# A change to a kernel

A Trainium2 kernel in Tile. Each change is traced through the code before it is run; then its result is given, and at the end why.

## The inputs

From the reference program:

~~~python
D_MODEL = 1024
BATCH = 1
SEQ = 1024
DEPTH = 2
N_A_LAYERS = DEPTH // 2
N_B_LAYERS = DEPTH - N_A_LAYERS
GLA_HEADS = 4
GLA_DK = D_MODEL // 2
GLA_DV = D_MODEL
GLA_HK = GLA_DK // GLA_HEADS
GLA_HV = GLA_DV // GLA_HEADS
GLA_GATE_RANK = 16
GLA_GATE_NORM = 16.0
GLA_CHUNK = 64
DIFF_HEADS = 8
DIFF_HD = D_MODEL // (2 * DIFF_HEADS)
DIFF_VD = 2 * DIFF_HD
DIFF_QK = DIFF_HEADS * 2 * DIFF_HD
DIFF_V = DIFF_HEADS * DIFF_VD
Q_BLOCK = 128
ROPE_THETA = 10000.0
D_FF = 2816
CONV_WIDTH = 3
EPS = 1e-6
kernel_name = 'yoco_gla_diffattn_convffn'
_drawn_inputs = setup_inputs
def setup_inputs(seed: int = 0) -> dict:
    key = jax.random.key(seed)
    ks = jax.random.split(key, 24)
    def nrm(k, shape, scale):
        return jax.random.normal(k, shape, jnp.float32) * scale
    def gain(k, shape):
        return 1.0 + 0.02 * jax.random.normal(k, shape, jnp.float32)
    D = D_MODEL
    return {
        'x': nrm(ks[0], (BATCH, SEQ, D), 1.0),
        'attn_norm_w': gain(ks[1], (DEPTH, D)),
        'ffn_norm_w': gain(ks[2], (DEPTH, D)),
        'gla_w_qkvg': nrm(ks[3], (N_A_LAYERS, D, 2 * GLA_DK + 2 * GLA_DV), D ** -0.5),
        'gla_w_gk1': nrm(ks[4], (N_A_LAYERS, D, GLA_GATE_RANK), D ** -0.5),
        'gla_w_gk2': nrm(ks[5], (N_A_LAYERS, GLA_GATE_RANK, GLA_DK), GLA_GATE_RANK ** -0.5),
        'gla_b_gk': nrm(ks[6], (N_A_LAYERS, GLA_DK), 0.1),
        'gla_onorm_w': gain(ks[7], (N_A_LAYERS, GLA_HV)),
        'gla_w_o': nrm(ks[8], (N_A_LAYERS, GLA_DV, D), GLA_DV ** -0.5),
        'kv_norm_w': gain(ks[9], (D,)),
        'w_kv': nrm(ks[10], (D, DIFF_QK + DIFF_V), D ** -0.5),
        'diff_w_q': nrm(ks[11], (N_B_LAYERS, D, DIFF_QK), D ** -0.5),
        'diff_lambda': nrm(ks[12], (N_B_LAYERS, 4, DIFF_HD), 0.1),
        'diff_subln_w': gain(ks[13], (N_B_LAYERS, DIFF_VD)),
        'diff_w_o': nrm(ks[14], (N_B_LAYERS, DIFF_V, D), DIFF_V ** -0.5),
        'ffn_w_in': nrm(ks[15], (DEPTH, D, 2 * D_FF), D ** -0.5),
        'ffn_conv_w': nrm(ks[16], (DEPTH, CONV_WIDTH, 2 * D_FF), CONV_WIDTH ** -0.5),
        'ffn_conv_b': nrm(ks[17], (DEPTH, 2 * D_FF), 0.02),
        'ffn_w_out': nrm(ks[18], (DEPTH, D_FF, D), D_FF ** -0.5),
        'final_norm_w': gain(ks[19], (D,)),
    }
def setup_inputs(seed=0):
    import zlib
    import numpy as np
    out = dict(_drawn_inputs(seed))
    spreads = {}
    factors = {'ffn_norm_w': 2.716,
     'gla_onorm_w': 3.798,
     'kv_norm_w': 3.954,
     'diff_subln_w': 5.78,
     'final_norm_w': 2.83}
    for name, (base, spread) in spreads.items():
        noise = np.random.default_rng([zlib.crc32(name.encode()), seed]).standard_normal(out[name].shape)
        drawn = base * np.exp(spread * noise) if base else spread * noise
        out[name] = __import__('jax').numpy.asarray(drawn.astype(out[name].dtype))
    for name, factor in factors.items():
        out[name] = (out[name] * factor).astype(out[name].dtype)
    return out
~~~

## The kernel

This version passes the check below. Parts that the changes do not touch are left out, as marked.

~~~python
import math
from collections import deque
from contextlib import ExitStack
import concourse.bass as bass
import concourse.tile as tile
from concourse import mybir
from concourse._compat import with_exitstack
F32 = mybir.dt.float32
F32R = mybir.dt.float32r
BF16 = mybir.dt.bfloat16
AF = mybir.ActivationFunctionType
ALU = mybir.AluOpType
AX = mybir.AxisListType
P = 128
S = 1024
D = 1024
ND = D // P
NB = S // P
HALF = 512
EPS = 1e-6
GH, GK, GV, GR = 4, 128, 256, 16
AH, HD, VD = 8, 64, 128
DFF = 2816
NF = DFF // P
NSLOT = 43
LAM_INIT = 0.8 - 0.6 * math.exp(-0.3 * 1)
NEG = -3.0e38
G_ATTN0, G_FFN0, G_FFN1, G_KV, G_ATTN1, G_FINAL = range(6)
@with_exitstack
def trunk(
    ctx: ExitStack,
    tc: tile.TileContext,
    xT: bass.AP,
    gains: bass.AP,
    gk1: bass.AP,
    gk2: bass.AP,
    bgk: bass.AP,
    onorm: bass.AP,
    w_gla: bass.AP,
    w_go: bass.AP,
# ... lines 41 to 43 left out
    w_v: bass.AP,
    w_k: bass.AP,
    w_q: bass.AP,
    lam_p: bass.AP,
    subln: bass.AP,
    w_do: bass.AP,
    cos_t: bass.AP,
    sin_t: bass.AP,
# ... lines 52 to 54 left out
):
    nc = tc.nc
    PE, ACT, DVE, POOL = nc.tensor, nc.scalar, nc.vector, nc.gpsimd
    const = ctx.enter_context(tc.tile_pool(name="const", bufs=1))
    up = ctx.enter_context(tc.tile_pool(name="up", bufs=NSLOT))
    sm = ctx.enter_context(tc.tile_pool(name="sm", bufs=3))
    pp = ctx.enter_context(tc.tile_pool(name="pp", bufs=8, space=bass.MemoryType.PSUM))
    dram = ctx.enter_context(tc.tile_pool(name="dram", bufs=1, space=bass.MemoryType.DRAM))
    count = [0]
    def uid(s):
        count[0] += 1
        return f"{s}_{count[0]}"
    def U(name, dt=F32):
        return up.tile([P, 1026], dt, tag="u", name=uid(name))[:, 0:1024]
    def rawtile(name):
        return up.tile([P, 1024], F32, tag="raw", name=uid(name), bufs=4)
    def PS(name):
        return pp.tile([P, 512], F32, tag="p", name=uid(name))
    def H(hf):
        return slice(hf * HALF, (hf + 1) * HALF)
    def tt(eng, o, a, b, op):
        eng.tensor_tensor(out=o, in0=a, in1=b, op=op)
    def stt(eng, o, a, s, b, op0, op1):
        eng.scalar_tensor_tensor(out=o, in0=a, scalar=s, in1=b, op0=op0, op1=op1)
    def lo_of(eng, lo, x, hi, scale=1.0):
        stt(eng, lo, x, scale, hi.bitcast(F32), ALU.mult, ALU.subtract)
    ctx.enter_context(tc.manual_schedule(engines={PE.engine, ACT.engine, nc.sync.engine}))
    ACT.preload_act_table_set("natural_log_exp_and_others")
    gains_sb = const.tile([P, 6, ND], F32, name="gains_sb")
    nc.sync.dma_start(gains_sb, gains.rearrange("p (g d) -> p g d", g=6))
    ones = const.tile([P, P], F32, name="ones")
    POOL.memset(ones, 1.0)
    nhalf = const.tile([P, NB], F32, name="nhalf")
    POOL.memset(nhalf, -0.5)
    def gain(g, d):
        return gains_sb[:, g, d:d + 1]
    plan = []
    for c in range(1):
        plan.append((gk1, None))
    for hd in range(GH):
        for j in range(6):
            plan.append((w_gla[hd * 6 + j], None))
    for d in range(ND):
        plan.append((w_go[d], None))
    def plan_ffn(l):
        for i in range(NF):
            plan.append((w_in[l, i], None))
            plan.append((w_in[l, NF + i], None))
            if i % 2 == 0 and 2 <= i <= NF - 4:
                plan.append((w_out[l, i - 2], None))
                plan.append((w_out[l, i - 1], None))
        for f in range(NF - 4, NF):
            plan.append((w_out[l, f], None))
    plan_ffn(0)
    for c in range(2):
        for j in range(4):
            plan.append((w_v[c * 4 + j], (G_KV, 2 * j, 2)))
    for h in range(AH):
        plan.append((w_k[h], (G_KV, 0, 8)))
        plan.append((w_q[h], (G_ATTN1, 0, 8)))
    for h in range(AH):
        plan.append((w_do[h], None))
    plan_ffn(1)
    loaded, ready = deque(), deque()
    nxt = [0]
    LOADS = 3
    AHEAD = 2
    def emit_load():
        src, g = plan[nxt[0]]
        nxt[0] += 1
        raw = rawtile("raw")
        nc.sync.dma_start(raw, src)
        loaded.append((raw, g))
    def emit_split(eng=DVE):
        if not loaded:
            emit_load()
        raw, g = loaded.popleft()
        hi = U("wh", F32R)
        lo = U("wl", F32R)
        if g is not None:
            gi, k0, nk = g
            rv = raw.rearrange("p (k n) -> p k n", k=nk)
            gb = gains_sb[:, gi, k0:k0 + nk].unsqueeze(2).broadcast_to([P, nk, 1024 // nk])
            tt(DVE, rv, rv, gb, ALU.mult)
        ACT.activation(hi, raw, AF.Copy)
        if eng is POOL:
            tt(POOL, lo, raw, hi.bitcast(F32), ALU.subtract)
        else:
            lo_of(DVE, lo, raw, hi)
        ready.append((hi, lo))
    def prefetch(n, eng=DVE):
        while len(ready) < n and (loaded or nxt[0] < len(plan)):
            emit_split(eng)
        while nxt[0] < len(plan) and len(loaded) + len(ready) < max(n, LOADS):
            emit_load()
    def take():
        prefetch(1)
        r = ready.popleft()
        prefetch(AHEAD)
        return r
    def proj_half(w, X, hf, ps=None, ks=range(ND)):
        wh, wl = (t.rearrange("p (k n) -> p k n", k=ND) for t in w)
        o = PS("pf") if ps is None else ps
        for k in ks:
            xh, xl = X[k]
            PE.matmul(o, wh[:, k], xh[:, H(hf)], start=(k == 0), stop=False)
            PE.matmul(o, wl[:, k], xh[:, H(hf)], start=False, stop=False)
            PE.matmul(o, wh[:, k], xl[:, H(hf)], start=False, stop=(k == ND - 1))
        return o
    def proj_F(w, X):
        return [proj_half(w, X, hf) for hf in range(2)]
    def rsqrt_small(y, ssq_ps, n, width, eps=None):
        m = sm.tile([P, NB], F32, tag="rs_m", name=uid("rs_m"))[:, 0:width]
        t = sm.tile([P, NB], F32, tag="rs_t", name=uid("rs_t"))[:, 0:width]
        y0 = sm.tile([P, NB], F32, tag="rs_y", name=uid("rs_y"))[:, 0:width]
# ... lines 170 to 176 left out
        DVE.tensor_scalar(out=t, in0=t, scalar1=-0.5, scalar2=1.5, op0=ALU.mult, op1=ALU.add)
        tt(DVE, y, y0, t, ALU.mult)
    def bcast_rows(col8, hf):
        ps = PS("rb")
        for b in range(4):
            c = col8[:, 4 * hf + b:4 * hf + b + 1]
            PE.matmul(ps[:, b * P:(b + 1) * P], c.broadcast_to([P, P]), ident, start=True, stop=True)
        return ps
    def split(x, scale=1.0, eng=DVE):
        xh = U("xh", F32R)
        xl = U("xl", F32R)
        ACT.activation(xh, x, AF.Copy, scale=scale)
        if eng is POOL:
            tt(POOL, xl, x, xh.bitcast(F32), ALU.subtract)
        else:
            lo_of(DVE, xl, x, xh, scale)
        return xh, xl
    class Norm:
        def __init__(self, g=None, want_split=True):
            self.X, self.n, self.g, self.want = [], 0, g, want_split
        def add(self, x):
            d = self.n
            self.n += 1
            if self.want:
                self.X.append(split(x, scale=1.0 if self.g is None else gain(self.g, d)))
            if d == 0:
                self.acc = U("ssq")
                ACT.activation(self.acc, x, AF.Square)
            else:
                sq = U("sq")
                ACT.activation(sq, x, AF.Square)
                tt(POOL if d < ND - 1 else DVE, self.acc, self.acc, sq, ALU.add)
        def finish1(self):
            st = PS("st")
            for b in range(NB):
                PE.matmul(st[:, b:b + 1], self.acc[:, b * P:(b + 1) * P], ones[:, 0:1], start=True, stop=True)
            self.rtok = sm.tile([P, NB], F32, tag="rtok", name=uid("rtok"), bufs=2)
            rsqrt_small(self.rtok, st[:, 0:NB], D, NB)
        def finish2(self):
            self.rbc = U("rbc")
            for hf in range(2):
                DVE.tensor_copy(self.rbc[:, H(hf)], bcast_rows(self.rtok, hf))
    nm = Norm(G_ATTN0)
    for d in range(ND):
        t = U("x")
        nc.sync.dma_start(t, xT[d])
        if d == 0:
            prefetch(1)
        nm.add(t)
    X = nm.X
    tps = proj_F(take(), X)
    ident = const.tile([P, P], F32, name="ident")
    nc.sync.dma_start(ident, ident_t)
    g2raw = U("g2raw")[:, 0:512]
    nc.sync.dma_start(g2raw, gk2)
    g2h = const.tile([P, 512], F32R, name="g2h")
    ACT.activation(g2h, g2raw, AF.Copy)
    lo_of(DVE, g2h[64:96], g2raw[64:96], g2h[64:96])
    bgk_sb = const.tile([P, GH], F32, name="bgk_sb")
    nc.sync.dma_start(bgk_sb, bgk)
    on_bc = const.tile([P, GV], F32, name="on_bc")
    nc.sync.dma_start(on_bc, onorm)
    qscale = GK ** -0.5
    inv = 1.0 / 16.0
    def blocks(t):
        return t.rearrange("p (b t) -> p b t", t=P)
    class Decay:
        def __init__(self, hd):
            self.hd = hd
        def gate(self):
            bias = bgk_sb[:, self.hd:self.hd + 1]
            ab = U("ab")
            self.mn = U("mn")
            for hf in range(2):
                gp = PS("gp")
                PE.matmul(gp, g2h[:, self.hd * P:(self.hd + 1) * P], T[:, H(hf)], start=True, stop=True)
                ACT.activation(ab[:, H(hf)], gp, AF.Abs, bias=bias)
                DVE.tensor_scalar(out=self.mn[:, H(hf)], in0=gp, scalar1=bias, scalar2=0.0, op0=ALU.add, op1=ALU.min)
            ACT.activation(ab, ab, AF.Exp, scale=-1.0)
            ACT.activation(ab, ab, AF.Ln, bias=1.0)
            tt(POOL, self.mn, self.mn, ab, ALU.subtract)
        def scan(self):
            b = self.b = U("b")
            for n in range(NB):
                tk = slice(n * P, (n + 1) * P)
                DVE.tensor_tensor_scan(out=b[:, tk], data0=ones, data1=self.mn[:, tk], initial=0.0,
                                       op0=ALU.mult, op1=ALU.add)
            self.dm = U("dm")
            tt(POOL, blocks(self.dm), blocks(b), blocks(b)[:, :, 63:64].broadcast_to([P, NB, P]), ALU.subtract)
        def exps(self):
            self.ep = U("ep")
            ACT.activation(self.ep, self.dm, AF.Exp, scale=inv)
            ACT.activation(self.dm, self.dm, AF.Exp, scale=-inv)
            ACT.activation(self.b, self.b, AF.Exp, scale=inv)
            self.dec = sm.tile([P, NB], F32, tag="dec", name=uid("dec"), bufs=2)
            DVE.tensor_copy(self.dec, blocks(self.b)[:, :, P - 1])
    class Head:
        def __init__(self, hd):
            self.hd = hd
            self.V = [U("v"), U("v")]
            self.W = [U("wg"), U("wg")]
            self.og, self.a, self.ssq = {}, {}, {}
            self.st = None
        def q(self, hf):
            if hf == 0:
                self.w = take()
                self.qps = []
            self.qps.append(proj_half(self.w, X, hf))
        def q_out(self):
            self.qr = U("qr")
            for hf in range(2):
                tt(DVE, self.qr[:, H(hf)], self.qps[hf], nm.rbc[:, H(hf)], ALU.mult)
        def k(self, hf):
            if hf == 0:
                self.w = take()
                self.kps = []
            else:
                prefetch(3)
            self.kps.append(proj_half(self.w, X, hf))
        def k_out(self):
            self.km = U("kr")
            for hf in range(2):
                tt(DVE, self.km[:, H(hf)], self.kps[hf], nm.rbc[:, H(hf)], ALU.mult)
            del self.kps, self.qps, self.w
        def decayed(self, dk):
            self.dec = dk.dec
            tt(DVE, self.km, self.km, dk.dm, ALU.mult)
            self.qm = U("qm")
            stt(DVE, self.qm, self.qr, qscale, dk.ep, ALU.mult, ALU.mult)
            self.ke = U("ke")
            tt(POOL, blocks(self.ke), blocks(self.km), blocks(dk.ep)[:, :, P - 1:P].broadcast_to([P, NB, P]), ALU.mult)
            stt(DVE, self.qr, self.qr, qscale, dk.b, ALU.mult, ALU.mult)
            self.qi = self.qr
        def vg(self, n):
# ... lines 311 to 328 left out
            sg = sm.tile([P, GV], F32, tag="t256", name=uid("sg"), bufs=6)
# ... lines 330 to 334 left out
        def scores(self, n):
            tk = slice(n * P, (n + 1) * P)
            wk = PS("wk")
            PE.matmul(wk[:, 0:P], self.km[:, tk], self.qm[:, tk], start=True, stop=True)
            if n < NB - 1:
                PE.transpose(wk[:, P:2 * P], self.ke[:, tk], ident)
            sc = sm.tile([P, P], F32, tag="t128", name=uid("sc"), bufs=5)
            ACT.activation(sc, wk[:, 0:P], AF.Copy)
            POOL.affine_select(out=sc, in_=sc, pattern=[[1, P]], compare_op=ALU.is_ge, fill=0.0, base=0,
                               channel_multiplier=-1)
            ket = None
            if n < NB - 1:
                ket = sm.tile([P, P], F32, tag="t128", name=uid("ket"), bufs=5)
                DVE.tensor_copy(ket, wk[:, P:2 * P])
            self.a[n] = sc, ket, wk
        def outputs(self, n):
# ... lines 351 to 362 left out
            if n < NB - 1:
                s = sm.tile([P, GV], F32, tag="t256", name=uid("state"), bufs=6)
# ... lines 365 to 369 left out
            if i == 0:
                self.ssq[j] = sm.tile([P, NB], F32, tag="ossq", name=uid("ossq"), bufs=2)
            junk = sm.tile([P, GV], F32, tag="t256", name=uid("junk"), bufs=6)
# ... lines 373 to 375 left out
        def norm(self, j):
            ro = sm.tile([P, NB], F32, tag="ro", name=uid("ro"), bufs=2)
            rsqrt_small(ro[:, 0:4], self.ssq[j][:, 0:4], GV, 4)
            for i in range(4):
                w = self.W[j][:, i * GV:(i + 1) * GV]
                ACT.activation(w, w, AF.Copy, scale=ro[:, i:i + 1])
        def turn(self, j):
            og = self.og[j] = U("og")
            for e in range(2):
                tp = PS("tp")
                for i in range(4):
                    PE.transpose(tp[:, i * P:(i + 1) * P], self.W[j][:, i * GV + e * P:i * GV + (e + 1) * P], ident)
                DVE.tensor_copy(og[:, H(e)], tp)
    od = [dram.tile([P, 2, S], F32, name=f"od{i}") for i in range(GH - 1)]
    def spill(hd, head, j):
        if hd < GH - 1:
            nc.sync.dma_start(od[hd][:, :, H(j)], head.og.pop(j).rearrange("p (e t) -> p e t", e=2))
    decs = [Decay(hd) for hd in range(GH)]
    hds = [None] * GH
    def begin(hd):
        hds[hd] = Head(hd)
    side = {}
    def after(hd, u, f, *a):
        side.setdefault(12 * hd + u, []).append((f, a))
    def gate_rank():
        tf = U("tf")
        for hf in range(2):
            tt(DVE, tf[:, H(hf)], tps[hf], nm.rbc[:, H(hf)], ALU.mult)
        ACT.activation(T, tf, AF.Copy)
        lo_of(DVE, T[32:64], tf[32:64], T[32:64])
    T = U("T", F32R)
# ... lines 407 to 414 left out
        def call(name, *a, hd=hd):
            getattr(hds[hd], name)(*a)
# ... lines 417 to 431 left out
    def run_side(u):
        for f, a in side.pop(u, ()):
            f(*a)
# ... lines 435 to 445 left out
    h, O = [], []
    nf = Norm(G_FFN0)
# ... lines 448 to 472 left out
        for hf in range(2):
# ... lines 474 to 479 left out
    cv = const.tile([P, 2, 2 * NF, 4], F32, name="cv")
    nc.sync.dma_start(cv, conv.rearrange("p (l f c) -> p l f c", l=2, c=4))
    def ffn(l, nm, nxt_norm):
        X = nm.X
        m = {}
        def conv_tile(f, pt):
            ut = up.tile([P, 1026], F32, tag="u", name=uid("u"))
            POOL.memset(ut[:, 0:2], 0.0)
            c = U("c")
            for hf in range(2):
                s0 = hf * HALF
                tt(DVE, ut[:, 2 + s0:2 + s0 + HALF], pt[hf], nm.rbc[:, H(hf)], ALU.mult)
            ACT.activation(c, ut[:, 2:2 + S], AF.Identity, scale=cv[:, l, f, 2:3], bias=cv[:, l, f, 3:4])
            stt(DVE, c, ut[:, 1:1 + S], cv[:, l, f, 1:2], c, ALU.mult, ALU.add)
            stt(DVE, c, ut[:, 0:S], cv[:, l, f, 0:1], c, ALU.mult, ALU.add)
            return c
        def inp(i):
# ... lines 497 to 514 left out
            m[i] = (mh, ml)
        def out_unit(ws, fs, d, hf):
            o = PS("out")
            wd = slice(d * P, (d + 1) * P)
            for j, f in enumerate(fs):
                wh, wl = ws[j]
                mh, ml = m[f]
                PE.matmul(o, wh[:, wd], mh[:, H(hf)], start=(j == 0), stop=False)
                PE.matmul(o, wl[:, wd], mh[:, H(hf)], start=False, stop=False)
                PE.matmul(o, wh[:, wd], ml[:, H(hf)], start=False, stop=(j == len(fs) - 1))
            tt(DVE, h[d][:, H(hf)], o, h[d][:, H(hf)], ALU.add)
        def outp_final(fs):
# ... lines 527 to 537 left out
            fin.finish2(1)
        def outp(fs, last=False):
            ws = [take() for _ in fs]
            for d in range(ND):
                if last and d == 2:
                    prefetch(4)
                for hf in range(2):
                    out_unit(ws, fs, d, hf)
                if last:
                    nxt_norm.add(h[d])
            for f in fs:
                del m[f]
        for i in range(NF):
            inp(i)
            if i % 2 == 0 and 2 <= i <= NF - 4:
                outp([i - 2, i - 1])
        outp([NF - 4, NF - 3])
        if nxt_norm is None:
            outp_final([NF - 2, NF - 1])
        else:
            outp([NF - 2, NF - 1], last=True)
    nkv = Norm()
    ffn(0, nf, nkv)
    lp = U("lp")[:, 0:4 * HD].rearrange("p (a d) -> p a d", a=4)
    nc.sync.dma_start(lp, lam_p.rearrange("p (a d) -> p a d", a=4))
    sub_sb = const.tile([P, 1], F32, name="sub_sb")
    nc.sync.dma_start(sub_sb, subln)
    maskb = const.tile([P, P], BF16, name="maskb")
    identb = const.tile([P, P], BF16, name="identb")
    DVE.tensor_copy(identb, ident)
    mraw = U("mraw")[:, 0:P]
    nc.sync.dma_start(mraw, maskb_t)
    DVE.tensor_copy(maskb, mraw)
    X = nkv.X
    ls = sm.tile([P, 2], F32, tag="ls", name="ls", bufs=1)
    lj = U("lj")[:, 0:2 * HD].rearrange("p (a d) -> p a d", a=2)
    for j in range(2):
        tt(DVE, lj[:, j], lp[:, 2 * j], lp[:, 2 * j + 1], ALU.mult)
    DVE.tensor_reduce(out=ls, in_=lj, axis=AX.X, op=ALU.add)
    le = sm.tile([P, 2], F32, tag="le", name="le", bufs=1)
    ACT.activation(le, ls, AF.Exp)
    nlam = const.tile([P, 1], F32, name="nlam")
    tt(DVE, nlam, le[:, 1:2], le[:, 0:1], ALU.subtract)
    DVE.tensor_scalar(out=nlam, in0=nlam, scalar1=-LAM_INIT, scalar2=None, op0=ALU.add)
    sub_w = const.tile([P, 1], F32, name="sub_w")
    DVE.tensor_scalar(out=sub_w, in0=sub_sb, scalar1=1.0 - LAM_INIT, scalar2=None, op0=ALU.mult)
    vd = [dram.tile([NB, P, 512], F32, name=f"vd{c}") for c in range(2)]
    kd = [dram.tile([P, S], F32, name=f"kd{i}") for i in range(AH)]
    qd = [dram.tile([P, S], F32, name=f"qd{i}") for i in range(AH)]
    def v_block(c, n, ws):
        vp = PS("vp")
        tk = slice(n * P, (n + 1) * P)
        for k in range(ND):
            xh, xl = X[k]
            wh = ws[k // 2][0][:, H(k % 2)]
            wl = ws[k // 2][1][:, H(k % 2)]
            PE.matmul(vp, xh[:, tk], wh, start=(k == 0), stop=False)
            PE.matmul(vp, xh[:, tk], wl, start=False, stop=False)
            PE.matmul(vp, xl[:, tk], wh, start=False, stop=(k == ND - 1))
        return vp
    def v_out(c, n, vp):
        vt = U("vt")[:, 0:512]
        ACT.activation(vt, vp, AF.Copy, scale=nkv.rtok[:, n:n + 1])
        nc.sync.dma_start(vd[c][n], vt)
    for c in range(2):
        ws = [take() for _ in range(4)]
        pend = []
        for n in range(NB):
            pend.append((c, n, v_block(c, n, ws)))
            if c == 0 and n == 0:
                nkv.finish1()
            if c == 0 and n == 2:
                nkv.finish2()
            if c == 1 or n >= 2:
                while pend:
                    v_out(*pend.pop(0))
    del ws, pend
    cosr = U("cosr")
    sinr = U("sinr")
    nc.sync.dma_start(cosr, cos_t)
    nc.sync.dma_start(sinr, sin_t)
    tt(POOL, cosr, cosr, nkv.rbc, ALU.mult)
    tt(POOL, sinr, sinr, nkv.rbc, ALU.mult)
    def rope_tile(dst, sc):
        w = take()
        xsb = U("xsb")
        y = U("y")
        for hf, ps in enumerate(proj_F(w, X)):
            ACT.activation(xsb[:, H(hf)], ps, AF.Copy, scale=sc)
            stt(DVE, y[:, H(hf)], ps, sc, cosr[:, H(hf)], ALU.mult, ALU.mult)
        xw = U("xw")
        for q in range(4):
            t = q ^ 1
            nc.sync.dma_start(xw[q * 32:(q + 1) * 32], xsb[t * 32:(t + 1) * 32])
        tt(POOL, xw, xw, sinr, ALU.mult)
        tt(DVE, y, y, xw, ALU.add)
        nc.sync.dma_start(dst, y)
    class Attn:
        def __init__(self, hh):
            self.KS, self.QH, self.QL = [], [], []
            self.p, self.ah, self.al = {}, {}, {}
            self.hh, self.raw = hh, deque()
        def load(self, j):
            r = rawtile("st")
            if j < 4:
                src = (kd if j % 2 == 0 else qd)[self.hh][(j // 2) * HD:(j // 2 + 1) * HD]
                nc.sync.dma_start(r[0:HD], src)
                nc.sync.dma_start(r[HD:P], src)
            else:
                e = (self.hh % 4) * VD
                nc.sync.dma_start(r.rearrange("p (b e) -> p b e", e=VD),
                                  vd[self.hh // 4].rearrange("b p e -> p b e")[:, :, e:e + VD])
            self.raw.append(r)
        def stack(self, j, eng=POOL):
            r = self.raw.popleft()
            hi = U("sh", F32R)
            ACT.activation(hi, r, AF.Copy)
            if j in (0, 2):
                tt(eng, hi[HD:P], r[HD:P], hi[HD:P].bitcast(F32), ALU.subtract)
                self.KS.append(hi)
                return
            lo = U("sl", F32R)
            tt(eng, lo, r, hi.bitcast(F32), ALU.subtract)
            if j == 4:
                self.vh, self.vl = hi, lo
            else:
                self.QH.append(hi)
                self.QL.append(lo)
        def begin(self):
            self.osb = U("osb")
            self.ss = sm.tile([P, NB], F32, tag="ss", name=uid("ss"), bufs=2)
            self.s2 = sm.tile([P, NB], F32, tag="s2", name=uid("s2"), bufs=2)
        def scores(self, i):
            L = (i + 1) * P
            qs = slice(i * P, (i + 1) * P)
            nch = 2 if L > HALF else 1
            mx = sm.tile([P, 2, 2], F32, tag="mx", name=uid("mx"))
            sums = sm.tile([P, 2, 2], F32, tag="sums", name=uid("sums"))
            es = []
            for c in range(2):
                sps = []
                for t in range(nch):
                    sp = PS("sp")
                    sps.append(sp)
                    l = min(L - t * HALF, HALF)
                    n = max(l, 256)
                    ks = self.KS[c][:, t * HALF:t * HALF + n]
                    diag = t == nch - 1
                    PE.matmul(sp[:, 0:n], self.QH[c][:, qs], ks, start=True, stop=False)
                    PE.matmul(sp[:, 0:n], self.QL[c][:, qs], ks, start=False, stop=not diag)
                    if diag:
                        PE.matmul(sp[:, l - P:l], identb, maskb, start=False, stop=True)
                    DVE.reduce_max(mx[:, c, t:t + 1], sp[:, 0:l], axis=AX.X, negate=True)
                if nch == 2:
                    tt(DVE, mx[:, c, 0:1], mx[:, c, 0:1], mx[:, c, 1:2], ALU.min)
                e = U("e")
                for t in range(nch):
                    l = min(L - t * HALF, HALF)
                    ACT.activation(e[:, t * HALF:t * HALF + l], sps[t][:, 0:l], AF.Exp, bias=mx[:, c, 0:1],
                                   accum_out=sums[:, c, t:t + 1])
                es.append(e)
            self.p[i] = es, sums
        def combine(self, i):
            L = (i + 1) * P
            es, sums = self.p[i]
            if L > HALF:
                tt(DVE, sums[:, :, 0], sums[:, :, 0], sums[:, :, 1], ALU.add)
            rc = sm.tile([P, 2], F32, tag="rc", name=uid("rc"))
            DVE.reciprocal(rc[:, 0:1], sums[:, 1, 0:1])
            stt(DVE, rc[:, 1:2], sums[:, 0, 0:1], nlam, rc[:, 0:1], ALU.mult, ALU.mult)
            stt(DVE, es[0][:, 0:L], es[1][:, 0:L], rc[:, 1:2], es[0][:, 0:L], ALU.mult, ALU.add)
            stt(DVE, self.s2[:, i:i + 1], sums[:, 0, 0:1], EPS, sums[:, 0, 0:1], ALU.mult, ALU.mult)
        def turn(self, i):
            p, j = divmod(i, 2)
            if j == 0:
                nt = (2 * p + 2 + 3) // 4
                self.ah[p] = [U("ah", F32R) for _ in range(nt)]
                self.al[p] = [U("al", F32R) for _ in range(nt)]
                c0 = ((2 * p + 1) % 4) * 256
                for t in (self.ah[p][-1], self.al[p][-1]):
                    POOL.memset(t[:, c0:c0 + P].bitcast(F32), 0.0)
            a = self.p.pop(i)[0][0]
            for t in range((i + 4) // 4):
                nbk = min(4, i + 1 - 4 * t)
                tp = PS("tp")
                for b in range(nbk):
                    kb = 4 * t + b
                    PE.transpose(tp[:, b * P:(b + 1) * P], a[:, kb * P:(kb + 1) * P], ident)
                src = tp[:, 0:nbk * P].rearrange("p (b q) -> p b q", q=P)
                dh = self.ah[p][t].rearrange("p (b q) -> p b q", q=256)[:, 0:nbk, j * P:(j + 1) * P]
                dl = self.al[p][t].rearrange("p (b q) -> p b q", q=256)[:, 0:nbk, j * P:(j + 1) * P]
                ACT.activation(dh, src, AF.Copy)
                lo_of(DVE, dl, src, dh)
        def values(self, p):
            pv = PS("pv")
            nk = 2 * p + 2
            ah, al = self.ah.pop(p), self.al.pop(p)
            for kb in range(nk):
                t, c0 = kb // 4, (kb % 4) * 256
                vs = slice(kb * VD, (kb + 1) * VD)
                PE.matmul(pv[:, 0:256], self.vh[:, vs], ah[t][:, c0:c0 + 256], start=(kb == 0), stop=False)
                PE.matmul(pv[:, 0:256], self.vl[:, vs], ah[t][:, c0:c0 + 256], start=False, stop=False)
                PE.matmul(pv[:, 0:256], self.vh[:, vs], al[t][:, c0:c0 + 256], start=False, stop=(kb == nk - 1))
            sq = sm.tile([P, 256], F32, tag="t256", name=uid("osq"), bufs=6)
            ACT.activation(sq, pv[:, 0:256], AF.Square)
            ACT.activation(self.osb[:, p * 256:(p + 1) * 256], pv[:, 0:256], AF.Copy)
            self.sq = sq
        def squares(self, p):
            st = PS("sv")
            for j in range(2):
                PE.matmul(st[:, j:j + 1], self.sq[:, j * P:(j + 1) * P], ones[:, 0:1], start=True, stop=True)
            DVE.tensor_copy(self.ss[:, 2 * p:2 * p + 2], st[:, 0:2])
        def norm(self):
            self.ro = sm.tile([P, NB], F32, tag="ro", name=uid("ro"), bufs=2)
            rsqrt_small(self.ro, self.ss, VD, NB, self.s2)
        def finish(self):
            for hf in range(2):
                stt(DVE, self.osb[:, H(hf)], self.osb[:, H(hf)], sub_w, bcast_rows(self.ro, hf), ALU.mult, ALU.mult)
            return split(self.osb, eng=POOL)
    on = {}
    fill = deque()
    n1 = Norm(G_FFN1)
    def wo_unit(ws, hs, d, hf, last):
        wd = slice(d * P, (d + 1) * P)
        o = PS("dwo")
        sl = H(hf)
        for j, q in enumerate(hs):
            wh, wl = ws[j]
            a, b = on[q]
            PE.matmul(o, wh[:, wd], a[:, sl], start=(j == 0), stop=False)
            PE.matmul(o, wl[:, wd], a[:, sl], start=False, stop=False)
            PE.matmul(o, wh[:, wd], b[:, sl], start=False, stop=(j == 1))
        tt(DVE, h[d][:, sl], o, h[d][:, sl], ALU.add)
        if hf == 1:
            if last:
                n1.add(h[d])
            if d == ND - 1:
                for q in hs:
                    del on[q]
    heads = {0: Attn(0)}
    steps = AH * NB
    def step(s):
        if 0 <= s + 3 < steps:
            a, i = divmod(s + 3, NB)
            if i == 0:
                heads[a].begin()
            heads[a].scores(i)
            if a + 1 < AH:
                if i == 0:
                    heads[a + 1] = Attn(a + 1)
                if i < 5:
                    heads[a + 1].load(i)
                if 2 <= i < 7:
                    heads[a + 1].stack(i - 2)
        if 0 <= s + 2 < steps:
            a, i = divmod(s + 2, NB)
            heads[a].combine(i)
            if a % 2 == 1 and i >= 6:
                prefetch(i - 5, POOL)
        if 0 <= s < steps:
            a, i = divmod(s, NB)
            heads[a].turn(i)
        if 0 <= s - 2 < steps:
            a, i = divmod(s - 2, NB)
            if i % 2 == 1:
                heads[a].values(i // 2)
        if 0 <= s - 3 < steps:
            a, i = divmod(s - 3, NB)
            if i % 2 == 1:
                heads[a].squares(i // 2)
            if i == NB - 1:
                heads[a].norm()
        if 0 <= s - 4 < steps:
            a, i = divmod(s - 4, NB)
            if i == NB - 1:
                on[a] = heads.pop(a).finish()
        if 0 <= s - 6 < steps:
            a, i = divmod(s - 6, NB)
            if i == NB - 1 and a % 2 == 1:
                hs = (a - 1, a)
                ws = [take(), take()]
                for d in range(ND):
                    for hf in range(2):
                        fill.append((ws, hs, d, hf, a == AH - 1))
        if fill:
            wo_unit(*fill.popleft())
    AHEAD = 1
    for hh in range(AH):
        if 2 <= hh <= 6:
            heads[0].load(hh - 2)
        if 3 <= hh <= 7:
            heads[0].stack(hh - 3, DVE)
        rope_tile(kd[hh], 1.0)
        if hh == AH - 1:
            step(-3)
        rope_tile(qd[hh], HD ** -0.5)
        if hh == AH - 1:
            step(-2)
    del X, cosr, sinr, nkv
    AHEAD = 0
    for s in range(-1, steps + 7):
        step(s)
    AHEAD = 2
    while fill:
        wo_unit(*fill.popleft())
    class Final:
        def __init__(self):
            self.hg = [U("hg") for _ in range(ND)]
            self.acc = U("fssq")
        def add(self, d, hf):
            x = h[d][:, H(hf)]
            a = self.acc[:, H(hf)]
            if d == 0:
                ACT.activation(a, x, AF.Square)
            else:
                sq = U("fsq")[:, 0:HALF]
                ACT.activation(sq, x, AF.Square)
                tt(DVE, a, a, sq, ALU.add)
            ACT.activation(self.hg[d][:, H(hf)], x, AF.Copy, scale=gain(G_FINAL, d))
        def finish1(self, hf):
            st = PS("st")
            for b in range(4):
                c = hf * HALF + b * P
                PE.matmul(st[:, b:b + 1], self.acc[:, c:c + P], ones[:, 0:1], start=True, stop=True)
            self.rt = sm.tile([P, NB], F32, tag="rtok", name=uid("rtok"), bufs=2)
            rsqrt_small(self.rt[:, 4 * hf:4 * hf + 4], st[:, 0:4], D, 4)
        def finish2(self, hf):
            rbc = U("rbc")[:, 0:HALF]
            DVE.tensor_copy(rbc, bcast_rows(self.rt, hf))
            for d in range(ND):
                o = self.hg[d][:, H(hf)]
                tt(POOL if d % 3 == 2 else DVE, o, o, rbc, ALU.mult)
                nc.sync.dma_start(out[d][:, H(hf)], o)
    ffn(1, n1, None)
def _layout(inputs):
    import numpy as np
    f = {k: np.asarray(v) for k, v in inputs.items()}
    a = {}
    c = np.ascontiguousarray
    a["xT"] = c(f["x"][0].T.reshape(ND, P, S))
    def pd(v):
        return v.reshape(-1, P).T
    a["gains"] = c(np.concatenate([pd(f["attn_norm_w"][0]), pd(f["ffn_norm_w"][0]), pd(f["ffn_norm_w"][1]),
                                   pd(f["kv_norm_w"]), pd(f["attn_norm_w"][1]), pd(f["final_norm_w"])], axis=1))
    def kt(w, k0=0, nk=ND):
        return w.reshape(ND, P, -1)[k0:k0 + nk].transpose(1, 0, 2).reshape(P, -1)
    g1 = f["gla_w_gk1"][0]
    pad = np.zeros((D, P), np.float32)
# ... lines 886 to 892 left out
    a["gk2"] = c(pad)
    a["bgk"] = c(f["gla_b_gk"][0].reshape(GH, P).T)
    a["onorm"] = c(np.broadcast_to(f["gla_onorm_w"][0][None], (P, GV)))
    w = f["gla_w_qkvg"][0]
    ch = []
    for hd in range(GH):
        ch.append(kt(w[:, hd * GK:(hd + 1) * GK]))
        ch.append(kt(w[:, 512 + hd * GK:512 + (hd + 1) * GK]))
        vg = np.concatenate([w[:, 1024 + hd * GV:1024 + (hd + 1) * GV], w[:, 2048 + hd * GV:2048 + (hd + 1) * GV]], axis=1)
        for j in range(4):
            ch.append(kt(vg, 2 * j, 2))
    a["w_gla"] = c(np.stack(ch))
    def cols(w):
        return c(np.stack([kt(w[:, i * P:(i + 1) * P]) for i in range(w.shape[1] // P)]))
    a["w_go"] = cols(f["gla_w_o"][0])
    a["w_in"] = c(np.stack([cols(f["ffn_w_in"][l]) for l in range(2)]))
    cw = np.concatenate([f["ffn_conv_w"], f["ffn_conv_b"][:, None]], axis=1)
    a["conv"] = c(cw.reshape(2, 4, 2 * NF, P).transpose(3, 0, 2, 1).reshape(P, -1))
    a["w_out"] = c(f["ffn_w_out"].reshape(2, NF, P, D))
    wkv = f["w_kv"]
    a["w_v"] = c(np.stack([kt(wkv[:, 1024 + g * 512:1024 + (g + 1) * 512], 2 * j, 2) for g in range(2) for j in range(4)]))
    a["w_k"] = cols(wkv[:, :1024])
    a["w_q"] = cols(f["diff_w_q"][0])
    a["lam_p"] = c(np.broadcast_to(f["diff_lambda"][0].reshape(1, -1), (P, 4 * HD)))
    a["subln"] = c(f["diff_subln_w"][0][:, None])
    a["w_do"] = c(f["diff_w_o"][0].reshape(AH, P, D))
    freq = (10000.0 ** (-np.arange(0, HD, 2, dtype=np.float64) / HD)).astype(np.float32)
    ang = (np.arange(S, dtype=np.float32)[None, :] * freq[:, None]).astype(np.float64)
    co = np.cos(ang).astype(np.float32)
    si = np.sin(ang).astype(np.float32)
    a["cos_t"] = c(np.concatenate([co, co, co, co]))
    a["sin_t"] = c(np.concatenate([-si, si, -si, si]))
    a["ident_t"] = np.eye(P, dtype=np.float32)
    a["maskb_t"] = np.where(np.arange(P)[None, :] > np.arange(P)[:, None], np.float32(NEG), np.float32(0)).astype(np.float32)
    return a
_INS = ["xT", "gains", "gk1", "gk2", "bgk", "onorm", "w_gla", "w_go", "w_in", "conv", "w_out", "w_v", "w_k", "w_q",
        "lam_p", "subln", "w_do", "cos_t", "sin_t", "ident_t", "maskb_t"]
def kernel(**inputs):
    import numpy as np
    import concourse.bacc as _bacc
    from concourse.bass_utils import run_bass_kernel_spmd as _run
    a = _layout(inputs)
    nc = _bacc.Bacc("TRN2", target_bir_lowering=False, num_devices=1)
    arrays, args = {}, []
    for name in _INS:
        arrays[f"in_{name}"] = a[name]
        args.append(nc.dram_tensor(f"in_{name}", a[name].shape, mybir.dt.from_np(a[name].dtype),
                                   kind="ExternalInput").ap())
    args.append(nc.dram_tensor("out_0", (ND, P, S), F32, kind="ExternalOutput").ap())
    with tile.TileContext(nc) as tc:
        trunk(tc, *args)
    r = _run(nc, [arrays], core_ids=[0])
    o = np.asarray(r.results[0]["out_0"])
    return np.ascontiguousarray(o.reshape(D, S).T)[None]
~~~

## The check

Each version is built for the chip and then run in the instruction-level simulator with its race detector on. The run must end, and the outputs must be finite and agree with the reference within bounds. A version can fail by a data race, a semaphore race, a deadlock, NaN or inf, wrong values, a read of memory that it has not written, or a refusal by the build. The simulator fills memory that was never written with NaN and refuses most reads of bytes that still belong to an earlier tile. Tile gives a tile its slot at its first write; tiles of one tag take their slots in the order in which the code first writes them, while other ready work may be reordered; a deadlock over slots is found when the kernel is built.

## Change 1, to the kernel above

~~~diff
--- before.py
+++ after.py
@@ -22,7 +22,7 @@
 AH, HD, VD = 8, 64, 128
 DFF = 2816
 NF = DFF // P
-NSLOT = 43
+NSLOT = 44
 LAM_INIT = 0.8 - 0.6 * math.exp(-0.3 * 1)
 NEG = -3.0e38
 G_ATTN0, G_FFN0, G_FFN1, G_KV, G_ATTN1, G_FINAL = range(6)
@@ -106,14 +106,16 @@
         for f in range(NF - 4, NF):
             plan.append((w_out[l, f], None))
     plan_ffn(0)
-    for c in range(2):
+    def plan_v(c):
         for j in range(4):
             plan.append((w_v[c * 4 + j], (G_KV, 2 * j, 2)))
-    for h in range(AH):
-        plan.append((w_k[h], (G_KV, 0, 8)))
-        plan.append((w_q[h], (G_ATTN1, 0, 8)))
-    for h in range(AH):
-        plan.append((w_do[h], None))
+    plan_v(0)
+    plan_v(1)
+    for hh in range(AH):
+        plan.append((w_k[hh], (G_KV, 0, 8)))
+        plan.append((w_q[hh], (G_ATTN1, 0, 8)))
+    for d in range(ND):
+        plan.append((w_do[d], None))
     plan_ffn(1)
     loaded, ready = deque(), deque()
     nxt = [0]
@@ -229,12 +231,12 @@
     nc.sync.dma_start(ident, ident_t)
     g2raw = U("g2raw")[:, 0:512]
     nc.sync.dma_start(g2raw, gk2)
-    g2h = const.tile([P, 512], F32R, name="g2h")
+    g2h = U("g2h", F32R)[:, 0:512]
     ACT.activation(g2h, g2raw, AF.Copy)
     lo_of(DVE, g2h[64:96], g2raw[64:96], g2h[64:96])
     bgk_sb = const.tile([P, GH], F32, name="bgk_sb")
     nc.sync.dma_start(bgk_sb, bgk)
-    on_bc = const.tile([P, GV], F32, name="on_bc")
+    on_bc = U("on_bc")[:, 0:GV]
     nc.sync.dma_start(on_bc, onorm)
     qscale = GK ** -0.5
     inv = 1.0 / 16.0
@@ -599,11 +601,18 @@
         vt = U("vt")[:, 0:512]
         ACT.activation(vt, vp, AF.Copy, scale=nkv.rtok[:, n:n + 1])
         nc.sync.dma_start(vd[c][n], vt)
+    vws = {}
+    def v_unit(c, n):
+        if n == 0:
+            vws[c] = [take() for _ in range(4)]
+        vp = v_block(c, n, vws[c])
+        if n == NB - 1:
+            del vws[c]
+        return vp
+    pend = []
     for c in range(2):
-        ws = [take() for _ in range(4)]
-        pend = []
         for n in range(NB):
-            pend.append((c, n, v_block(c, n, ws)))
+            pend.append((c, n, v_unit(c, n)))
             if c == 0 and n == 0:
                 nkv.finish1()
             if c == 0 and n == 2:
@@ -611,20 +620,26 @@
             if c == 1 or n >= 2:
                 while pend:
                     v_out(*pend.pop(0))
-    del ws, pend
+    del pend, h
     cosr = U("cosr")
     sinr = U("sinr")
     nc.sync.dma_start(cosr, cos_t)
     nc.sync.dma_start(sinr, sin_t)
     tt(POOL, cosr, cosr, nkv.rbc, ALU.mult)
     tt(POOL, sinr, sinr, nkv.rbc, ALU.mult)
-    def rope_tile(dst, sc):
-        w = take()
-        xsb = U("xsb")
-        y = U("y")
-        for hf, ps in enumerate(proj_F(w, X)):
-            ACT.activation(xsb[:, H(hf)], ps, AF.Copy, scale=sc)
-            stt(DVE, y[:, H(hf)], ps, sc, cosr[:, H(hf)], ALU.mult, ALU.mult)
+    rp = {}
+    def rope_unit(dst, sc, hf):
+        if hf == 0:
+            rp["w"] = take()
+            rp["xsb"] = U("xsb")
+            rp["y"] = U("y")
+        xsb, y = rp["xsb"], rp["y"]
+        ps = proj_half(rp["w"], X, hf)
+        ACT.activation(xsb[:, H(hf)], ps, AF.Copy, scale=sc)
+        stt(DVE, y[:, H(hf)], ps, sc, cosr[:, H(hf)], ALU.mult, ALU.mult)
+        if hf == 0:
+            return
+        rp.clear()
         xw = U("xw")
         for q in range(4):
             t = q ^ 1
@@ -632,6 +647,8 @@
         tt(POOL, xw, xw, sinr, ALU.mult)
         tt(DVE, y, y, xw, ALU.add)
         nc.sync.dma_start(dst, y)
+    def kq_units(hh):
+        return [(rope_unit, dst, sc, hf) for dst, sc in ((kd[hh], 1.0), (qd[hh], HD ** -0.5)) for hf in range(2)]
     class Attn:
         def __init__(self, hh):
             self.KS, self.QH, self.QL = [], [], []
@@ -753,93 +770,114 @@
         def finish(self):
             for hf in range(2):
                 stt(DVE, self.osb[:, H(hf)], self.osb[:, H(hf)], sub_w, bcast_rows(self.ro, hf), ALU.mult, ALU.mult)
-            return split(self.osb, eng=POOL)
-    on = {}
-    fill = deque()
-    n1 = Norm(G_FFN1)
-    def wo_unit(ws, hs, d, hf, last):
-        wd = slice(d * P, (d + 1) * P)
-        o = PS("dwo")
-        sl = H(hf)
-        for j, q in enumerate(hs):
-            wh, wl = ws[j]
-            a, b = on[q]
-            PE.matmul(o, wh[:, wd], a[:, sl], start=(j == 0), stop=False)
-            PE.matmul(o, wl[:, wd], a[:, sl], start=False, stop=False)
-            PE.matmul(o, wh[:, wd], b[:, sl], start=False, stop=(j == 1))
-        tt(DVE, h[d][:, sl], o, h[d][:, sl], ALU.add)
-        if hf == 1:
-            if last:
-                n1.add(h[d])
-            if d == ND - 1:
-                for q in hs:
-                    del on[q]
+    osp = [dram.tile([P, S], F32, name=f"osp{i}") for i in range(AH - 1)]
+    fill = {a: [] for a in range(AH)}
+    for a in range(AH - 1):
+        fill[a] += kq_units(a + 1)
+    for f, *args in kq_units(0):
+        f(*args)
     heads = {0: Attn(0)}
+    for j in range(4):
+        heads[0].load(j)
+        heads[0].stack(j, DVE)
     steps = AH * NB
-    def step(s):
-        if 0 <= s + 3 < steps:
-            a, i = divmod(s + 3, NB)
-            if i == 0:
-                heads[a].begin()
-            heads[a].scores(i)
-            if a + 1 < AH:
-                if i == 0:
-                    heads[a + 1] = Attn(a + 1)
-                if i < 5:
-                    heads[a + 1].load(i)
-                if 2 <= i < 7:
-                    heads[a + 1].stack(i - 2)
+    h, O, O7 = [], [], []
+    AHEAD = 1
+    def residual():
+        for xh, xl in X:
+            t = U("h")
+            tt(POOL, t, xh.bitcast(F32), xl.bitcast(F32), ALU.add)
+            h.append(t)
+        X.clear()
+    def o_load(k):
+        t = rawtile("osr")
+        nc.sync.dma_start(t, osp[k])
+        O.append(split(t))
+    wo = {}
+    def wo_part(d, hf, ks):
+        if d not in wo:
+            wo[d] = [take(), None, None]
+        w = wo[d]
+        w[1 + hf] = proj_half(w[0], O, hf, w[1 + hf], ks)
+    def do_fill(a, n):
+        for f, *args in fill[a][:n]:
+            f(*args)
+        del fill[a][:n]
+    for s in range(-2, steps + 4):
+        a2, i2 = divmod(s + 2, NB)
         if 0 <= s + 2 < steps:
-            a, i = divmod(s + 2, NB)
+            if i2 == 0:
+                heads[a2].begin()
+                if a2 > 0:
+                    heads[a2].load(4)
+            heads[a2].scores(i2)
+            if i2 == 1:
+                if a2 == 0:
+                    heads[0].load(4)
+                heads[a2].stack(4)
+            if a2 + 1 < AH:
+                if i2 == 5:
+                    heads[a2 + 1] = Attn(a2 + 1)
+                    heads[a2 + 1].load(0)
+                    heads[a2 + 1].load(1)
+                if i2 == 7:
+                    heads[a2 + 1].stack(0, DVE)
+                    heads[a2 + 1].load(2)
+                    heads[a2 + 1].stack(1)
+                    heads[a2 + 1].load(3)
+                    heads[a2 + 1].stack(2, DVE)
+                    heads[a2 + 1].stack(3)
+            nf = len(fill[a2])
+            do_fill(a2, -(-nf // (NB - i2)))
+            if a2 == AH - 2 and i2 == NB - 1:
+                residual()
+            if a2 == AH - 1:
+                if i2 < 4:
+                    o_load(i2)
+                else:
+                    wo_part(0, i2 % 2, [2 * (i2 // 6), 2 * (i2 // 6) + 1])
+        if 0 <= s + 1 < steps:
+            a, i = divmod(s + 1, NB)
             heads[a].combine(i)
-            if a % 2 == 1 and i >= 6:
-                prefetch(i - 5, POOL)
+        if 0 <= s - 1 < steps:
+            a, i = divmod(s - 1, NB)
+            if i % 2 == 1:
+                heads[a].values(i // 2)
         if 0 <= s < steps:
             a, i = divmod(s, NB)
             heads[a].turn(i)
         if 0 <= s - 2 < steps:
             a, i = divmod(s - 2, NB)
             if i % 2 == 1:
-                heads[a].values(i // 2)
-        if 0 <= s - 3 < steps:
-            a, i = divmod(s - 3, NB)
-            if i % 2 == 1:
                 heads[a].squares(i // 2)
             if i == NB - 1:
                 heads[a].norm()
-        if 0 <= s - 4 < steps:
-            a, i = divmod(s - 4, NB)
+        if 0 <= s - 3 < steps:
+            a, i = divmod(s - 3, NB)
             if i == NB - 1:
-                on[a] = heads.pop(a).finish()
-        if 0 <= s - 6 < steps:
-            a, i = divmod(s - 6, NB)
-            if i == NB - 1 and a % 2 == 1:
-                hs = (a - 1, a)
-                ws = [take(), take()]
-                for d in range(ND):
+                heads[a].finish()
+                if a < AH - 1:
+                    nc.sync.dma_start(osp[a], heads.pop(a).osb)
+                else:
+                    O7.append(split(heads.pop(a).osb))
+        if s >= steps:
+            for k in range(4 + s - steps, min(5 + s - steps, AH - 1)):
+                o_load(k)
+                for hf in range(2):
+                    wo_part(0, hf, [k])
+                if k == AH - 2:
                     for hf in range(2):
-                        fill.append((ws, hs, d, hf, a == AH - 1))
-        if fill:
-            wo_unit(*fill.popleft())
-    AHEAD = 1
-    for hh in range(AH):
-        if 2 <= hh <= 6:
-            heads[0].load(hh - 2)
-        if 3 <= hh <= 7:
-            heads[0].stack(hh - 3, DVE)
-        rope_tile(kd[hh], 1.0)
-        if hh == AH - 1:
-            step(-3)
-        rope_tile(qd[hh], HD ** -0.5)
-        if hh == AH - 1:
-            step(-2)
-    del X, cosr, sinr, nkv
-    AHEAD = 0
-    for s in range(-1, steps + 7):
-        step(s)
+                        wo_part(1, hf, range(AH - 1))
     AHEAD = 2
-    while fill:
-        wo_unit(*fill.popleft())
+    O += O7
+    n1 = Norm(G_FFN1)
+    for d in range(ND):
+        for hf in range(2):
+            wo_part(d, hf, range(AH - 1 if d < 2 else 0, AH))
+            tt(DVE, h[d][:, H(hf)], wo[d][1 + hf], h[d][:, H(hf)], ALU.add)
+        del wo[d]
+        n1.add(h[d])
+    del O, O7
     class Final:
         def __init__(self):
             self.hg = [U("hg") for _ in range(ND)]
@@ -915,7 +953,7 @@
     a["w_q"] = cols(f["diff_w_q"][0])
     a["lam_p"] = c(np.broadcast_to(f["diff_lambda"][0].reshape(1, -1), (P, 4 * HD)))
     a["subln"] = c(f["diff_subln_w"][0][:, None])
-    a["w_do"] = c(f["diff_w_o"][0].reshape(AH, P, D))
+    a["w_do"] = cols(f["diff_w_o"][0])
     freq = (10000.0 ** (-np.arange(0, HD, 2, dtype=np.float64) / HD)).astype(np.float32)
     ang = (np.arange(S, dtype=np.float32)[None, :] * freq[:, None]).astype(np.float64)
     co = np.cos(ang).astype(np.float32)
~~~

### Trace

1. Hunks in order.
- `NSLOT` 43→44: tag `u` in SBUF.
- Plan: `plan_v`, `hh` in place of `h`, `w_do` taken per `d`.
- `g2h` and `on_bc` move from `const` into tag `u`.
- V loop: `v_unit`, `vws`; `del pend, h`.
- `rope_tile` becomes `rope_unit`, one half each, with state in `rp`.
- `finish` no longer splits. The pipeline is rewritten with shorter offsets, DRAM tiles `osp`, `residual`, `o_load` and `wo_part`, whose PSUM tiles live across steps.
- Host: `w_do` laid out by `cols`.

2. Space. A `u` slot is 1026·4 = 4104 bytes, padded to 4128. 44 slots make 181632 and raw makes 16384, together 198016. Printed const tiles: 192+512+32+512+32+1408+32+256+256+32+32 = 3296. Printed `sm` tiles: `t256` 6144, `t128` 2560, small ones about 1024, so 9728. The sum is 211040. The Trainium skill's SBUF page gives about 208 KiB usable, 212992 bytes. Relative to before, growth is 4128−2048−1024 = 1056. Somewhat under 2000 bytes remain for unprinted small tiles, so the build has room on what is shown.

3. Names. `del pend, h` removes a closure variable, which Python allows. `h, O, O7 = [], [], []` rebinds it before `residual` appends, and `out_unit` and `Final` read it afterwards. `nf = len(...)` overwrites a Norm already consumed by `ffn(0, nf, nkv)`. `AHEAD` is still assigned in `trunk`, which `take` reads.

4. Does `residual` rebuild the stream? `nkv = Norm()` has `g=None`, so `split` uses scale 1.0 and `lo` is x minus hi. `tt(POOL, t, xh.bitcast(F32), xl.bitcast(F32), ALU.add)` gives x back up to the rounding of `lo`. All operands are in SBUF, legal for POOL. It runs at a2=6, i2=7, after `do_fill`. With nf=4, ceil(4/8)=1, ceil(3/7)=1, 1, 1: rope units end at i2=3, and `fill[7]` is empty. No later reader of `X` exists after `X.clear()`.

5. Weight order. The plan alternates `w_k[hh]`, `w_q[hh]`, and `kq_units` takes k then q. `w_do` via `cols` gives [p,(k n)] = w[k·128+p, d·128+n]; `proj_half` uses `wh[:, k]` against `O[k]`, head k's 128 rows. Output chunk d is correct, and takes come as d=0,1,2...

6. Is every product added once? For d=0: i2=4 gives hf0 [0,1]; i2=5 hf1 [0,1]; i2=6 hf0 [2,3]; i2=7 hf1 [2,3]. In the tail s−steps=0,1,2 gives k=4,5,6, and 3 gives an empty range. d=1 gets range(7) at k=6. The last loop gives range(7,8) for d<2 and range(0,8) for the rest. `start=(k == 0)` and `stop=(k == ND - 1)` therefore occur once per group. Each group holds its own bank tile; the skill's PSUM page ties `first_mm` clearing to one bank, so groups in other banks do not clear these bits.

7. Data through DRAM. `osp[a]` is written at s=8a+10: a=3 at 40, read at s=57 (i2=3, s+2=59); a=6 at 58, read at 66. `kd/qd` for head a+1 are stored by i2=3 and loaded from i2=5. Tile orders the DRAM tile accesses. Raw deque: stack(0), load(2), stack(1), load(3), stack(2), stack(3) pops 0,1,2,3 in order, and `load(4)` meets an empty deque. At most four raws are live: two `loaded` plus two.

8. Stage order. Head a: scores s+2, combine s+1, turn s, values s−1, squares s−2, finish s−3. values(p) needs turn(2p+1), done one step earlier. It stands before the next turn, so one `ah/al` pair is alive. `self.sq` is made at one step, used at the next, and replaced after two. `norm` follows the last `squares`. The first read of `vh` is values(0), while stack(4) ran at i2=1. Order holds.

9. Do 44 slots suffice in attention? Count by first write to last access. At i2=1 of a middle head: X 16, cos/sin 2, prior `vh, vl, osb` 3, current K/Q 6, current V 2, e tiles 2+2+1, `ah/al` 4, w 2, ready 2, `xsb, y` 2: 44. The current `osb` is not written until values(0) at i2=4. w is free once the projection ends, before `xw` is written. So it fits exactly.

10. i2=2: X 16, cos/sin 2, prior 3, current 8, e 5, `ah/al` 4, ready 2, w 2, `xsb, y` 2: 44 again. The earlier k tile's `xsb, y, xw` must drain first; their DMAs, multiply, add and store need no further slot and precede on the sync queue. At i2=7 the six new stacks follow the last scores, which free six K/Q tiles: 38 plus 6. No cycle.

11. Ending: at d=7, `take` under `AHEAD = 2` splits another weight: h 8, O 16, n1.X 14, acc 1, w 2, ready 2 make 43, plus hi and lo makes 45. Does the missing slot block? hi gets the 44th; lo, on DVE, waits. The d=7 matmuls need only the w already held, O and PSUM, so they run and release sixteen O tiles. The later tile `xh` for d=7 comes after those adds anyway. Not a deadlock.

12. PSUM: the held `wo` tiles number two during head 7 and four in the tail. scores(7) needs four banks, 2+4=6 of 8, and slots come from a free pool, as long-lived `u` tiles beside short ones show. Tail: four remain for bcast and projection, drained by DVE.

13. `g2h` and `on_bc` add two live tiles in the GLA phase with one slot more. Lines 407 to 431 and parts of `vg` and `outputs` are left out, so that peak cannot be formed. It stays the open risk. Their dtype and slices are the same as before.

14. Forecast: no fault found in values, order or legality. The riskiest accesses are slot use at i2=1 and in the last `wo_part` loop. The first is closed by the count of 44, the second by matmuls that do not depend on the waiting lo. What remains is a slot deadlock in the unseen GLA lines. A pass is the likelier outcome.

Verdict before the run: it passes the check (chance of passing: 72 in 100).

### Result

The version passed the check.

## Why change 1 passed

A near version deadlocked:

~~~text
DeadlockException: Deadlock detected!
Tile e_1454_9154 (needed by I-9155, InstActivation from kernel.py::713) is waiting for a slot of tag 'u' of pool 'up' (bufs=44); all of that tag's slots are held by ah_1445_9128, ah_1446_9129, al_1447_9130, al_1448_9131, cosr_1265_8271, e_1433_9055, osb_1293_8452, sh_1313_8520, sh_1414_9001, sh_1416_9007, sh_1419_9014, sh_1420_9017, sinr_1266_8272, sl_1314_8522, sl_1417_9009, sl_1421_9019, wh_1324_8580, wh_1352_8718, wh_1355_8725, wh_1358_8732, wh_1436_9064, wl_1325_8581, wl_1353_8719, wl_1356_8726, wl_1359_8733, wl_1437_9065, xh_1188_7780, xh_1193_7802, xh_1203_7837, xh_1208_7860, xh_1213_788 [cut]
[cut]
~~~

From that version to this one:

~~~diff
--- before.py
+++ after.py
@@ -111,9 +111,8 @@
             plan.append((w_v[c * 4 + j], (G_KV, 2 * j, 2)))
     plan_v(0)
+    plan_v(1)
     for hh in range(AH):
         plan.append((w_k[hh], (G_KV, 0, 8)))
         plan.append((w_q[hh], (G_ATTN1, 0, 8)))
-        if hh == 1:
-            plan_v(1)
     for d in range(ND):
         plan.append((w_do[d], None))
@@ -612,13 +611,14 @@
         return vp
     pend = []
-    for n in range(NB):
-        pend.append((0, n, v_unit(0, n)))
-        if n == 0:
-            nkv.finish1()
-        if n == 2:
-            nkv.finish2()
-        if n >= 2:
-            while pend:
-                v_out(*pend.pop(0))
+    for c in range(2):
+        for n in range(NB):
+            pend.append((c, n, v_unit(c, n)))
+            if c == 0 and n == 0:
+                nkv.finish1()
+            if c == 0 and n == 2:
+                nkv.finish2()
+            if c == 1 or n >= 2:
+                while pend:
+                    v_out(*pend.pop(0))
     del pend, h
     cosr = U("cosr")
@@ -772,11 +772,7 @@
                 stt(DVE, self.osb[:, H(hf)], self.osb[:, H(hf)], sub_w, bcast_rows(self.ro, hf), ALU.mult, ALU.mult)
     osp = [dram.tile([P, S], F32, name=f"osp{i}") for i in range(AH - 1)]
-    def v_fill(n):
-        v_out(1, n, v_unit(1, n))
     fill = {a: [] for a in range(AH)}
     for a in range(AH - 1):
         fill[a] += kq_units(a + 1)
-    for a, ns in ((0, (0, 1, 2)), (1, (3, 4, 5)), (2, (6, 7))):
-        fill[a] += [(v_fill, n) for n in ns]
     for f, *args in kq_units(0):
         f(*args)
~~~

The place that decides is tag `u` during attention. `X` holds 16 slots, `cosr` and `sinr` two. At i2=1 of a middle head the rest are the older head's `vh`, `vl`, `osb`, six K/Q tiles, the current V pair, five `e` tiles, four `ah`/`al`, one weight in use, one ready pair, `xsb` and `y`: 44, exactly `NSLOT`. Eight more would not fit.

What keeps them out is the loop `for c in range(2):` around `v_unit(c, n)`, with `plan_v(1)` right after `plan_v(0)`. Both V projections end before `heads = {0: Attn(0)}`, and the last read of each half's four split weights comes at `n == NB - 1`, where `del vws[c]` drops them.

The near version put the second projection's loads in the plan after `hh == 1` and its blocks in `fill[0]` to `fill[2]`. `vws[1]` was taken at n=0 and lived until n=7, over several steps of scores. Its message shows that: `wh_1324`, `wh_1352`, `wh_1355`, `wh_1358` with their `wl` partners are likely those eight tiles, beside a further pair `wh_1436`/`wl_1437`, while `e_1454_9154` waits for a slot of 44. The rule, that a tile keeps its slot until its last access, comes from Tile's slot allocation and the message. That build gave no program.

On a chip. No chip run of this version is shown, and a pass in the simulator leaves that open.

The trace in hindsight. The forecast was right. Steps 9 and 10 decided it: the recount gives 44 at i2=1 and i2=2, and 38 plus 6 at i2=7, with no V weight among them. The trace did not say why none is there, which is the loop placement.

Step 7 is false in "a=3 at 40": the store is at s=8·3+10=34. The read at s=57 still comes later, so the conclusion stands.

Step 2 recounts to 211040 bytes, and step 11 to 43 and 45. Step 13 rested on left-out GLA lines; the passing build settles that doubt, and with it step 2's unseen small tiles and step 11's waiting `lo`. Step 12's bank count of 6 of 8 also held.

To carry over. When projection work is moved between the steps of a software pipeline in Tile, count the weight tiles it keeps alive from its first unit to its last and add them to that tag's peak against `bufs`.
